# A change to a kernel

A Trainium2 kernel in raw Bass. Each change is traced through the code before it is run; then its result is given, and at the end why.

## The inputs

From the reference program:

~~~python
D_MODEL = 2048
BATCH = 1
SEQ = 256
DEPTH = 2
CHUNK = 64
EXPAND = 2
D_INNER = EXPAND * D_MODEL
HEAD_DIM = 128
N_HEADS = D_INNER // HEAD_DIM
N_LEFT_CHUNKS = 8
BAND = (N_LEFT_CHUNKS + 1) * CHUNK
REL_CLIP = 256
N_REL = 2 * REL_CLIP + 1
Q_BLOCK = 128
N_A_LAYERS = DEPTH // 2
N_B_LAYERS = DEPTH - N_A_LAYERS
EPS = 1e-6
NEG_INF = -1e30
N_META = 16
D_MIX = D_MODEL
CONV_W = D_MIX // 4
CONV_K = 31
HEAD_DIM_2 = 64
N_HEADS_2 = (D_MIX // 2) // HEAD_DIM_2
N_KV = 4
GROUP = N_HEADS_2 // N_KV
ATT_W = N_HEADS_2 * HEAD_DIM_2
KV_W = N_KV * HEAD_DIM_2
WINDOW = 128
BLOCK = 128
ROT_DIM = HEAD_DIM_2 // 4
ROPE_THETA = 500000.0
LRU_W = D_MIX // 4
LRU_HEADS = 8
LRU_HEAD_DIM = LRU_W // LRU_HEADS
LRU_CONV_K = 4
LRU_C = 8.0
IN_WIDTHS = (CONV_W, CONV_W, CONV_W,
             ATT_W, KV_W, KV_W, ATT_W,
             LRU_W, LRU_W)
IN_TOTAL = sum(IN_WIDTHS)
OUT_IN = CONV_W + ATT_W + LRU_W
LN_EPS = 1e-5
DEEPNORM_ALPHA = (2.0 * DEPTH) ** 0.25
NEG_INF_2 = -1e30
def setup_inputs(seed=0):
    out = dict(first_inputs(seed))
    for name, value in second_inputs(seed + 1).items():
        if name != "x":
            out[name + "_2"] = value
    return out
def setup_inputs(seed=0):
    import zlib
    import numpy as np
    out = dict(_drawn_inputs(seed))
    spreads = {}
    factors = {'a_norm': 8.0,
     'a_rel_bias': 8.0,
     'kv_norm': 8.0,
     'f_w': 2.912,
     'b_norm': 8.0,
     'final_norm': 2.888,
     'ln_in_g_2': 2.863,
     'conv_dw_b_2': 8.0,
     'conv_ln_g_2': 52.633,
     'conv_ln_b_2': 52.553,
     'conv_pw_b_2': 38.531,
     'attn_sinks_2': 48.367,
     'lru_conv_b_2': 8.0,
     'lru_ba_2': 200.0,
     'lru_bx_2': 64.0,
     'ln_in_b_2': 4.008}
    for name, (base, spread) in spreads.items():
        noise = np.random.default_rng([zlib.crc32(name.encode()), seed]).standard_normal(out[name].shape)
        drawn = base * np.exp(spread * noise) if base else spread * noise
        out[name] = __import__('jax').numpy.asarray(drawn.astype(out[name].dtype))
    for name, factor in factors.items():
        out[name] = (out[name] * factor).astype(out[name].dtype)
    return out
~~~

## The kernel

This version passes the check below. Parts that the changes do not touch are left out, as marked.

~~~python
from contextlib import ExitStack
import concourse.bass as bass
from concourse import mybir
import itertools
import numpy as np
F32 = mybir.dt.float32
F32R = mybir.dt.float32r
ALU = mybir.AluOpType
ACT = mybir.ActivationFunctionType
AX_X = mybir.AxisListType.X
P = 128
D = 2048
KT = D // P
S = 256
META = 16
T = S + META
# ... lines 17 to 35 left out
DEPTH = 2
HD = 64
HEADS_2 = 16
PAIRS_2 = HEADS_2 // 2
KV_HEADS = 4
ROT = 16
TAPS = 31
CT = 4
# ... lines 44 to 50 left out
U_K, U_V, U_Q, U_PAIR, U_CGATE = 4, 5, 6, 10, 18
N_LRU, N_PW, LAYER_PIECES = 67, 84, 115
O_OUT, LAYER_OUTPUTS = 20, 28
# ... lines 54 to 71 left out
def shape_constants():
    q = np.arange(P)[:, None]
    k = np.arange(P)[None, :]
    parts = {}
    parts["ident"] = (q == k).astype(np.float32)
    parts["ones"] = np.ones((P, P), np.float32)
    parts["tri"] = (q <= k).astype(np.float32)
    head = np.arange(P) % 2
    parts["twice"] = (q == np.arange(4 * META)[None, :] // 2).astype(np.float32)
    parts["head_of"] = np.stack([(head == e).astype(np.float32) for e in range(2)], 1)
    chunked = np.where(k < (q // CHUNK + 1) * CHUNK, 0.0, NEG).astype(np.float32)
    causal = np.where(k <= q, 0.0, NEG).astype(np.float32)
    seen = np.zeros((P, P), np.float32)
    parts["mask_a"] = np.concatenate([chunked, seen, chunked], 1)
    parts["mask_b"] = np.concatenate([causal, seen, causal], 1)
    meta = np.zeros((P, META), np.float32)
    window = np.where(k > q, 0.0, NEG).astype(np.float32)
    parts["mask_2"] = -np.concatenate([meta, causal, meta, window, causal], 1)
    half = ROT // 2
# ... lines 91 to 115 stand in the diff
        columns += a.shape[1]
    return at, np.concatenate(list(parts.values()), 1)
class Region:
    def __init__(self, tensor):
        self.tensor, self.at = tensor, 0
    def take(self, *shape):
        n = int(np.prod(shape))
        flat = self.tensor[:, self.at:self.at + n]
        self.at += n
        assert self.at <= self.tensor.shape[1], self.at
        if len(shape) == 1:
            return flat
        names = "abc"[:len(shape)]
        sizes = {x: s for x, s in zip(names, shape)}
        return flat.rearrange(f"p ({' '.join(names)}) -> p {' '.join(names)}", **sizes)
class Steps:
    def __init__(self, engine, sem):
        self.engine, self.sem, self.base, self.done = engine, sem, 0, 0
# ... lines 134 to 142 left out
def build_program(nc, io, const_at):
    with ExitStack() as ctx:
        def sb(name, shape, dt=F32):
            return ctx.enter_context(nc.sbuf_tensor(name, shape, dt))
        def sem(name):
            return ctx.enter_context(nc.semaphore(name))
# ... lines 149 to 153 left out
        scratch = sb("scratch", [P, 18680])
        consts = sb("consts", [P, 2 * P])
        gains = sb("gains", [P, len(VECTORS) * KT])
        proj = ctx.enter_context(nc.psum_tensor("proj", [P, 4, 512], F32))
        ps_s = ctx.enter_context(nc.psum_tensor("ps_s", [P, 2, 512], F32))
        ps_t = ctx.enter_context(nc.psum_tensor("ps_t", [P, 2, 512], F32))
# ... lines 160 to 171 left out
        part = one.take(2, S)
# ... lines 173 to 188 left out
        before = p_t.rearrange("p a b -> p (a b)")
# ... lines 190 to 198 left out
        two = Region(scratch)
        slots = two.take(28, T)
        val, glu, a_gates = slots[:, 0:4, :], slots[:, 4:8, :], slots[:, 0:8, :]
        c_gates = slots[:, 0:4, :]
        att = slots[:, 8:16, :]
        k_spread = slots[:, 16:20, :]
        lru_r, r_gates = slots[:, 20:24, :], slots[:, 24:28, :]
        lru_t = slots[:, 16:20, :]
        r_pad = two.take(CT, T + 3)
        c_pad = two.take(CT, T + TAPS - 1)
        lru_i, lru_a = r_pad[:, :, 3:3 + T], c_pad[:, :, TAPS - 1:TAPS - 1 + T]
        v_all = two.take(2, KV_HEADS * HD)
        ptm = two.take(T)
# ... lines 212 to 219 stand in the diff
        temp0 = two.at
        s2 = two.take(146 + T, 2)
        pt2 = two.take(2, 384)
        sm_even = two.take(META + 1, 2)
        turn_t = two.take(2, T)
        v_turned_meta = turn_t.rearrange("p a b -> p (a b)")[:, 0:KV_HEADS * HD]
        rc = two.take(CT, T)
        c_mu, c_mean, c_rstd = turn_t[:, 0, :], turn_t[:, 1, :], turn_t[:, 0, :]
        spare = Region(scratch)
        spare.at = temp0
        k_raw = spare.take(2, T)
        v_raw = spare.take(2, T)
        spare.at = temp0
        tanh_2 = [rc, spare.take(CT, T)]
        two.at = max(one.at, two.at)
# ... lines 235 to 261 left out
        def token_rows(first, count):
            return x_res[:, first:first + count, META:T].rearrange("p k (t f) -> p t k f", t=2)
        sides = [operand[:, n * SIDE:(n + 1) * SIDE].rearrange("p (k n) -> p k n", n=RAW_T) for n in range(4)]
        raws = [sides[2 * l:2 * l + 2] for l in range(2)]
        norms = [sides[2 - 2 * l:4 - 2 * l] for l in range(2)]
# ... lines 267 to 272 stand in the diff
        pieces_used = sem("pieces_used")
        half_copied = sem("half_copied")
        proj_free = sem("proj_free")
# ... lines 276 to 290 left out
        root_ready = sem("root_ready")
        mean_ready = sem("mean_ready")
# ... lines 293 to 332 left out
        consts_2_in = sem("consts_2_in")
# ... lines 334 to 353 left out
        glu_fixed = sem("glu_fixed")
        glu_tanh = sem("glu_tanh")
        val_fixed = sem("val_fixed")
        val_ready = sem("val_ready")
        kv_fixed = sem("kv_fixed")
# ... lines 359 to 371 stand in the diff
        neg_max_ready = sem("neg_max_ready")
        exp_2_done = sem("exp_2_done")
# ... lines 374 to 391 left out
        gate_used = sem("gate_used")
# ... lines 393 to 436 left out
        def _(sp):
# ... lines 438 to 449 left out
            for dst, name in ((tri, "tri"), (masks["A"], "mask_a"), (masks["B"], "mask_b")):
                at, n = const_at[name]
                sp.dma_start(dst, c[:, at:at + n]).then_inc(consts_in, 16)
# ... lines 453 to 475 left out
            for phase in phases:
# ... lines 477 to 479 left out
                load_pair(phase, 0, False, first=phase == "B")
# ... lines 481 to 483 left out
                with sp.Fori(0, OUT_N) as j:
                    for half in range(2):
                        load_unit(UNIT0[phase] + UNITS_ATT + 2 * j + half, w_out_of[phase], half * D, j * UNIT_N)
            sp.wait_ge(og_split, 16)
            sp.dma_start(meta_in, io["meta_tokens_2"]).then_inc(meta_landed, 16)
            for l in range(DEPTH):
# ... lines 490 to 497 stand in the diff
            def load_piece(src):
                p = next(next_piece)
# ... lines 500 to 502 left out
            def rows_of(w, chunk, column):
                rows = w[chunk * PK * P:(chunk + 1) * PK * P, column:column + UNIT_N]
                return rows.rearrange("(k p) n -> p k n", p=P)
            for l in range(DEPTH):
                w_in, w_out = io["w_in_2"][l], io["w_out_2"][l]
                for unit, column in enumerate(UNIT_COLUMNS):
                    for chunk in range(PIECES):
                        if unit == 16 and chunk == 3:
# ... lines 511 to 520 left out
                for j in range(2, OUT_N):
                    if l + 1 == DEPTH and j == 4:
                        sp.wait_ge(y_split, 7 * DEPTH)
                        for n, dst in ((0, gain_row), (1, shift_row)):
                            row = io["layer_rows"][l, n * KT:(n + 1) * KT, :].rearrange("(a r) p -> a (r p)", a=1)
                            sp.dma_start(dst, row.to_broadcast([P, D])).then_inc(final_rows_in, 16)
# ... lines 527 to 536 left out
        def _(pool):
            pool.wait_ge(consts_in, 16 * 5)
            for phase in phases:
                if phase == "B":
                    pool.wait_ge(cum_copied, 1)
                with pool.Fori(0, PAIRS) as i:
# ... lines 543 to 553 left out
                    else:
                        for t, cols, keys in ((0, slice(0, P), P), (1, slice(P, 384), S)):
                            m = pool.tensor_tensor(bias[:, :, cols], bias_raw[:, :, 0:keys],
                                                   cum_pair[:, t, :].unsqueeze(2).to_broadcast([P, 2, keys]), ALU.add)
                        m.then_inc(decay_ready, 1)
                        pool.wait_ge(decay_ready, i + 1)
                        m = pool.tensor_tensor(bias, bias, mask.unsqueeze(1).to_broadcast([P, 2, 384]), ALU.add)
                    m.then_inc(bias_ready, 1)
# ... lines 562 to 567 stand in the diff
                pool.tensor_tensor(lru_i, lru_i, rc, ALU.mult).then_inc(lru_ix, 1)
                pool.wait_ge(gate_used, 5 * l + 3)
# ... lines 570 to 575 stand in the diff
            act.sem_inc(o_2_taken, 1)
            def split_hi(unit, s):
                piece = unit * PIECES + s
# ... lines 579 to 581 left out
            def copy_half(last_unit, output, bank):
                act.wait_ge(pieces_used, PIECES * (last_unit + 2))
                act.wait_ge(proj_free, output + 2)
                act.activation(part, proj[:, 2 * bank:2 * bank + 2, S:512], ACT.Copy).then_inc(half_copied, 1)
            def scale_half_values(last_unit, bank):
                act.wait_ge(pieces_used, PIECES * (last_unit + 2))
                for t in range(2):
                    m = act.activation(part[:, t, :], proj[:, 2 * bank + t, S:512], ACT.Copy, scale=rstd_column[:, t:t + 1])
# ... lines 590 to 632 left out
            def pair(phase, i, last, first=False):
# ... lines 634 to 666 left out
                act.activation(p_t, ps_t[:, :, 0:384], ACT.Copy).then_inc(pt_ready, 1)
# ... lines 668 to 679 left out
            def raw_his(l, pairs):
                dst = raws[l][0]
# ... lines 682 to 688 left out
            for phase in phases:
                r = phases.index(phase)
                if phase == "B":
# ... lines 692 to 700 left out
                    act.activation(gate_t, gate_u, ACT.Exp, scale=-1.0).then_inc(gate_exp, 1)
# ... lines 702 to 750 left out
            def hi(count):
                for _ in range(count):
                    p = next(next_hi)
                    s = p % PIECES
                    act.wait_ge(raw_landed[s], 16 * (p // PIECES) + 16)
                    act.wait_ge(pieces_used, p + 1)
                    act.activation(w_hi[:, s], w_raw[:, s], ACT.Copy).then_inc(hi_ready, 1)
            for l in range(DEPTH):
                p0 = PIECE_2 + LAYER_PIECES * l
                o0 = OUTPUT_2 + LAYER_OUTPUTS * l
# ... lines 761 to 768 left out
                def take(unit, dst, scale=1.0, sides=None, cols=slice(0, T)):
                    output = o0 + unit
                    act.wait_ge(pieces_used, p0 + last_piece(unit) + 1 + PIECES)
                    act.wait_ge(proj_free, output + 2)
                    banks = proj[:, 2 * (output % 2):2 * (output % 2) + 2, :]
                    m = act.activation(dst[:, :, cols], banks[:, :, cols], ACT.Copy, scale=scale)
                    if sides is not None:
                        m = act.activation(sides, banks[:, :, T:RAW_T], ACT.Copy, scale=scale)
                    m.then_inc(proj_free, 1)
                def take_raw(unit):
                    dst = k_raw if unit == U_K else v_raw if unit == U_V else slots[:, 2 * unit:2 * unit + 2, :]
# ... lines 780 to 796 left out
                act.activation(ln_mu, ps_s[:, 0, 0:T], ACT.Copy, scale=1.0 / D).then_inc(ln_mu_ready, 1)
# ... lines 798 to 810 left out
                if l == 0:
                    act.wait_ge(rows_landed, 16 * 3 * DEPTH)
                    act.wait_ge(exp_lam_in, 1)
                    act.activation(small[:, 1], small[:, 0], ACT.Exp, scale=-1.0).then_inc(exp_lam, 1)
# ... lines 815 to 835 left out
                act.wait_ge(glu_fixed, l + 1)
# ... lines 837 to 840 left out
                def shift_kv(which, dst):
                    act.wait_ge(kv_fixed, 2 * l + which + 1)
# ... lines 843 to 849 stand in the diff
                hi(1)
                in_hi_of(3)
# ... lines 852 to 858 left out
                for t in range(CT):
                    b = VEC["conv_dw_b"] + t
# ... lines 861 to 874 stand in the diff
                                       scale=-1.0)
                    if l + 1 < DEPTH:
                        m = act.activation(sms[i % 2][0:META, META, :], sinks[0:META, l, head:head + 2], ACT.Copy, scale=-1.0)
                    m.then_inc(sinks_in, 1)
                def exponentials(i):
# ... lines 880 to 882 left out
                    for h in range(2):
                        act.activation(s2[:, 0:145, h], s2[:, 0:145, h], ACT.Exp, bias=neg_max[:, 0, h:h + 1], scale=-1.0,
                                       accum_out=sums_2[:, 0, h:h + 1])
                        m = act.activation(s2[:, 145:418, h], s2[:, 145:418, h], ACT.Exp, bias=neg_max[:, 1, h:h + 1], scale=-1.0,
                                           accum_out=sums_2[:, 1, h:h + 1])
                        if l + 1 < DEPTH:
                            m = act.activation(sm[0:META, :, h], sm[0:META, :, h], ACT.Exp, bias=neg_max[0:META, 2, h:h + 1],
                                               scale=-1.0, accum_out=sums_2[0:META, 2, h:h + 1])
# ... lines 891 to 901 left out
                def copy_turned(i):
# ... lines 903 to 907 left out
                    act.activation(pt2, ps_t[:, :, 0:384], ACT.Copy).then_inc(pt2_ready, 1)
# ... lines 909 to 914 left out
                def copy_head_outputs(i):
                    act.wait_ge(o_2_done, PAIRS_2 * l + i + 1)
                    act.activation(att[:, i, live], ps_t[:, 0, live], ACT.Copy).then_inc(o_2_taken, 1)
                def take_recurrent(t):
# ... lines 919 to 922 left out
                    banks = (ps_s, proj[:, 2 * ((o0 + 17) % 2):2 * ((o0 + 17) % 2) + 2], ps_t, ps_s)[t]
                    for n, dst in ((0, lru_r), (1, lru_i)):
                        column = VEC[("lru_ba", "lru_bx")[n]] + t
                        m = act.activation(dst[:, t, :], banks[:, n, 0:T], ACT.Identity, bias=vec[:, column:column + 1])
                    m.then_inc(lru_taken, 1)
                def hi_of(src, rows, cols=live):
                    act.activation(y_hi[:, rows, cols], src[:, :, cols], ACT.Copy).then_inc(y_hi_ready, 1)
                def gate_tanhs(count, src):
                    if count < 4:
                        act.wait_ge(proj_free, o0 + U_PAIR + 1 + 2 * count + 3)
                    if count > 2:
# ... lines 934 to 939 stand in the diff
                    hi(1)
                    if i >= 1:
                        copy_turned(i - 1)
                    if i == 7:
                        act.wait_ge(c_summed, l + 1)
                        act.activation(c_mu[:, live], conv_sums, ACT.Copy, scale=1.0 / CONV_D).then_inc(c_mu_ready, 1)
                    if i >= 1:
                        copy_turned_meta(i - 1)
                    if i == 2:
                        act.wait_ge(proj_free, o0 + U_PAIR + 1 + 3)
                        w = VEC["lru_conv_w"]
                        for t in range(CT):
                            b = VEC["lru_conv_b"] + t
                            m = act.activation(rc[:, t, :], r_pad[:, t, 0:T], ACT.Identity, scale=vec[:, w + t:w + t + 1],
# ... lines 954 to 966 left out
                    elif i >= 1:
# ... lines 968 to 971 left out
                    if i == 5:
                        act.wait_ge(rc_tap, 4 * l + 4)
                        hi_of(rc, slice(8, 12), slice(0, T))
                    hi(1)
# ... lines 976 to 981 stand in the diff
                    if i == 7:
                        act.wait_ge(lru_c_ready, 1)
                        act.wait_ge(lru_gates, l + 1)
                        act.wait_ge(scores_2_done, PAIRS_2 * l + 8)
                        for t in range(CT):
                            m = act.activation(lru_t[:, t, :], lru_r[:, t, :], ACT.Tanh, scale=lru_c8[:, 0, l, t:t + 1])
                        m.then_inc(lru_tanh, 1)
                        act.wait_ge(c_sq_summed, l + 1)
                        for t in range(CT):
                            m = act.activation(lru_a[:, t, :], lru_r[:, t, :], ACT.Exp, scale=lru_c8[:, 1, l, t:t + 1])
                        m.then_inc(lru_exp, 1)
                        act.wait_ge(lru_ix, l + 1)
                        gate_tanhs(2, a_gates[:, 0:4, :])
                    hi(1)
                    if i < 2:
# ... lines 997 to 1005 stand in the diff
                hi(1)
                copy_turned(7)
                copy_turned_meta(7)
                gate_tanhs(3, a_gates[:, 4:8, :])
# ... lines 1010 to 1015 left out
                hi_of(att[:, 0:4, :], slice(0, 4))
# ... lines 1017 to 1035 left out
                act.wait_ge(gate_used, 5 * l + 4)
                hi_of(conv, slice(12, 16))
                hi(3)
                act.wait_ge(proj_free, o0 + U_CGATE + 1 + 3)
# ... lines 1040 to 1043 left out
                for half in range(2):
                    act.wait_ge(pieces_used, p0 + N_PW + half + 1 + PIECES)
                    banks = (ps_t, ps_s)[half]
# ... lines 1047 to 1052 left out
                for half in range(2):
                    act.wait_ge(y_ready, 4 * l + 3 + half)
# ... lines 1055 to 1060 left out
                def chunk_stats(j):
                    z = token_rows(2 * j, 2)
                    act.wait_ge(proj_free, o0 + O_OUT + j + 3)
# ... lines 1064 to 1074 left out
                for j in range(OUT_N):
# ... lines 1076 to 1079 left out
                    if l + 1 < DEPTH:
                        act.wait_ge(proj_free, o0 + O_OUT + j + 3)
# ... lines 1082 to 1089 left out
            def last_chunk_stats(t):
# ... lines 1091 to 1093 left out
                act.wait_ge(proj_free, o0 + O_OUT + j + 3 + t)
# ... lines 1095 to 1107 left out
        def _(pe):
            pe.sem_inc(pieces_used, PIECES)
            def multiply(unit, bank, rhs, first=True, last=True, chunk_wait=None):
                for s in range(PIECES):
# ... lines 1112 to 1114 left out
                    for kk in range(PK):
                        k = s * PK + kk
                        for t in range(2):
                            cols = slice(t * P, (t + 1) * P)
# ... lines 1119 to 1162 left out
            def pair(phase, i, last, first=False):
# ... lines 1164 to 1174 left out
                multiply(unit + 1, 1, other, chunk_wait=first_wait if first else None)
# ... lines 1176 to 1238 left out
            for phase in phases:
# ... lines 1240 to 1255 left out
                def halves(j, bank, peeled=False, meta=False):
# ... lines 1257 to 1267 left out
                    multiply(unit + 1, bank, gated[:, KT:2 * KT], first=False, chunk_wait=wait)
# ... lines 1269 to 1293 left out
            for l in range(DEPTH):
                o0 = OUTPUT_2 + LAYER_OUTPUTS * l
                raw, norm, y = raws[l], norms[l], ys[l]
                live = slice(0 if l + 1 < DEPTH else META, T)
                conv_sums = proj[:, 2 * ((o0 + U_PAIR + 6) % 2) + 1, live]
                def pieces(output, operand_2, chunks, cols=live, halfway=None, counted=True):
                    bank = 2 * ((o0 + output) % 2)
                    for chunk in chunks:
                        if chunk == 0:
                            pe.wait_ge(proj_free, o0 + output + 1)
                        multiply_piece(proj[:, bank:bank + 2], operand_2, chunk, chunk == 0, chunk == PIECES - 1, cols, halfway,
                                       counted)
# ... lines 1306 to 1317 left out
                for chunk in range(PIECES):
                    pe.wait_ge(raw_split, OUT_N * l + 2 * chunk + 2)
                    pieces(0, raw, (chunk,), slice(0, RAW_T))
                    if chunk == 1:
                        mean_sums()
                pieces(1, raw, (0, 1, 2, 3), slice(0, RAW_T))
                pieces(2, raw, (0, 1, 2), slice(0, RAW_T))
                square_sums()
                pieces(2, raw, (3,), slice(0, RAW_T))
# ... lines 1327 to 1344 stand in the diff
                        for r in range(2):
                            m = pe.transpose(ps_t[:, r, t * P:(t + 1) * P], v_raw[:, t, META + r * P:META + (r + 1) * P], ident)
                    m.then_inc(v_turned, 1)
                def double_meta_values():
# ... lines 1349 to 1386 stand in the diff
                    k = [k_spread[HD * h:HD * h + HD, i // 2, :] for h in range(2)]
                    for h in range(2):
# ... lines 1389 to 1407 left out
                def turn_meta_probabilities(i):
# ... lines 1409 to 1411 left out
                    pe.wait_ge(proj_free, o0 + output + 3)
# ... lines 1413 to 1428 left out
                def recurrent_gates():
                    pe.wait_ge(y_split, 7 * l + 1)
                    pe.wait_ge(neg_max_ready, PAIRS_2 * l + 7)
                    pe.wait_ge(proj_free, o0 + 17 + 1)
                    s = next_split()
                    other = 2 * ((o0 + 17) % 2)
                    for t in range(CT):
                        banks = (ps_s, proj[:, other:other + 2], ps_t, ps_s)[t]
                        if t == 2:
                            pe.wait_ge(o_2_taken, PAIRS_2 * l + 7)
                        if t == 3:
                            pieces(U_PAIR + 6, norm, (3,), counted=False)
                            pe.wait_ge(lru_taken, CT * l + 1)
                        for side in range(2):
                            m = products(banks[:, side, 0:T], s, t, slice(side * P, (side + 1) * P),
# ... lines 1444 to 1447 left out
                for i in range(PAIRS_2):
                    unit = U_PAIR + i
                    cols = live if i >= 2 else slice(0, T)
                    if i == 7:
# ... lines 1452 to 1458 stand in the diff
                    turn_probabilities(i - 1)
                    score(i)
                    if i == 7:
                        pe.wait_ge(conv_tap, TAPS * (l + 1))
                        pe.wait_ge(proj_free, o0 + unit - 1 + 3)
# ... lines 1464 to 1466 left out
                    pieces(unit, norm, (1,), cols, halfway=lambda: turn_meta_probabilities(i - 1))
                    head_values(i - 1)
                    pieces(unit, norm, (2,), cols)
# ... lines 1470 to 1485 left out
                def token_pieces(output, groups):
                    bank = 2 * ((o0 + output) % 2)
                    for group in groups:
                        if group == 0:
                            pe.wait_ge(proj_free, o0 + output + 1)
# ... lines 1491 to 1547 left out
                if l + 1 == DEPTH:
                    output = O_OUT + OUT_N - 1
                    bank = 2 * ((o0 + output) % 2)
                    pe.wait_ge(proj_free, o0 + output + 1)
                    parts = []
# ... lines 1553 to 1572 left out
        def _(dve):
# ... lines 1574 to 1581 left out
            def take_output(output, bank, dst):
                dve.wait_ge(half_copied, output + 1)
                dve.tensor_tensor(dst, proj[:, 2 * bank:2 * bank + 2, 0:S], part, ALU.add).then_inc(proj_free, 1)
# ... lines 1585 to 1614 left out
            def h_los(first, vector, dst, pairs):
                for pair_of_tiles in pairs:
                    dve.wait_ge(h_hi, first + pair_of_tiles + 1)
# ... lines 1618 to 1643 left out
            def gated_lo(r, c):
                dve.wait_ge(og_hi, 8 * r + c + 1)
                chunk = slice(4 * c, 4 * c + 4)
# ... lines 1647 to 1706 left out
            def copy_meta_and_rows():
# ... lines 1708 to 1718 left out
                dve.tensor_copy(tap_columns.rearrange("p l n -> p (l n)"), ps_t[:, 0, 0:DEPTH * CONV_ROWS]).then_inc(rows_copied, 1)
# ... lines 1720 to 1851 left out
            def over(row, n):
                return row.unsqueeze(1).to_broadcast([P, n, row.shape[-1]])
# ... lines 1854 to 1861 left out
            for l in range(DEPTH):
                p0 = PIECE_2 + LAYER_PIECES * l
                o0 = OUTPUT_2 + LAYER_OUTPUTS * l
# ... lines 1865 to 1867 left out
                def centre(c):
# ... lines 1869 to 1875 left out
                    else:
                        chunk = x_res[:, 4 * c:4 * c + 4, :]
# ... lines 1878 to 1884 left out
                def scale(c):
                    chunk = x_res[:, 4 * c:4 * c + 4, :]
                    dve.tensor_tensor(chunk, chunk, over(ln_rstd, 4), ALU.mult).then_inc(ln_scaled, 1)
# ... lines 1888 to 1962 left out
                dve.wait_ge(proj_free, o0 + 3 + 3)
                fix(glu, 2, glu_fixed)
# ... lines 1965 to 1967 left out
                dve.wait_ge(proj_free, o0 + U_K + 3)
                fix(k_raw, U_K, kv_fixed)
                lo(1)
                scale(3)
                lo(1)
# ... lines 1973 to 1988 stand in the diff
                    for r in range(2):
                        dve.tensor_copy(v_all[:, r, :], ps_t[:, r, 0:2 * P]).then_inc(v_all_ready, 1)
                def spread_meta_values():
                    dve.wait_ge(v_meta_doubled, l + 1)
                    doubled = ps_s[0:2 * META, 1, 0:2 * P].rearrange("p (k d) -> p k d", d=HD)
                    for e in range(2):
# ... lines 1995 to 2011 stand in the diff
                        dve.wait_ge(conv_tap, TAPS * l + tap)
                        for t in range(CT):
# ... lines 2014 to 2018 left out
                lo(1)
                dve.wait_ge(glu_tanh, l + 1)
                dve.wait_ge(val_ready, l + 1)
# ... lines 2022 to 2034 stand in the diff
                lo(1)
                copy_values()
                lo(1)
# ... lines 2038 to 2050 stand in the diff
                    n = PAIRS_2 * l + i
                    dve.wait_ge(scores_2_done, n + 1)
                    by_head = s2.rearrange("p c h -> p h c")
                    meta_by_head = sms[i % 2][0:META].rearrange("p c h -> p h c")
                    dve.tensor_tensor(by_head[:, :, 0:144], mask_2[:, 0:144].unsqueeze(1).to_broadcast([P, 2, 144]),
                                      ps_s[:, :, 0:144], ALU.subtract)
                    m = dve.tensor_tensor(by_head[:, :, 146:418], mask_2[:, 144:416].unsqueeze(1).to_broadcast([P, 2, T]),
                                          ps_s[:, :, 144:416], ALU.subtract)
                    if l + 1 < DEPTH:
                        m = dve.tensor_tensor(meta_by_head[:, :, 0:META],
                                              mask_2[0:META, META:2 * META].unsqueeze(1).to_broadcast([META, 2, META]),
# ... lines 2062 to 2069 left out
                def recurrent_taps(tap):
                    w = VEC["lru_conv_w"] + CT * tap
                    dve.wait_ge(rc_tap, 4 * l + tap)
                    for t in range(CT):
                        m = dve.scalar_tensor_tensor(rc[:, t, :], r_pad[:, t, tap:tap + T], vec[:, w + t:w + t + 1], rc[:, t, :],
                                                     ALU.mult, ALU.add)
                    m.then_inc(rc_tap, 1)
                def y_lo_of(count, src, rows, cols=live):
                    dve.wait_ge(y_hi_ready, 7 * l + count)
                    return dve.tensor_tensor(y_lo[:, rows, cols], src[:, :, cols], y_hi[:, rows, cols].bitcast(F32), ALU.subtract)\
                              .then_inc(y_split, 1)
                conv_sums = proj[:, 2 * ((o0 + U_PAIR + 6) % 2) + 1, live]
                def silu_of(count, dst, half):
                    dve.wait_ge(gate_tanh, 5 * l + count)
                    dve.scalar_tensor_tensor(dst[:, :, live], gate_tanh_of[count - 1][:, :, live], 1.0, half[:, :, live], ALU.add, ALU.mult).then_inc(gate_used, 1)
                    dve.wait_ge(gate_used, 5 * l + count)
# ... lines 2086 to 2092 stand in the diff
                    taps_now = TAPS_DURING[3 + i]
                    add_taps(min(1, taps_now))
                    if i == 7:
                        dve.wait_ge(c_mu_ready, l + 1)
                        dve.tensor_tensor(conv[:, :, live], conv[:, :, live], over(c_mu[:, live], CT), ALU.subtract).then_inc(c_centred, 1)
# ... lines 2098 to 2121 left out
                    if i == 7:
                        silu_of(2, a_gates[:, 0:4, :], a_gates[:, 0:4, :])
                        dve.tensor_tensor(att[:, 0:4, live], att[:, 0:4, live], a_gates[:, 0:4, live], ALU.mult).then_inc(y_ready, 1)
# ... lines 2125 to 2135 left out
                dve.tensor_tensor(conv[:, :, live], conv[:, :, live], over(c_rstd[:, live], CT), ALU.mult).then_inc(c_scaled, 1)
# ... lines 2137 to 2158 left out
                for half in range(2):
                    rows = slice(2 * half, 2 * half + 2)
                    dve.wait_ge(pw_taken, 2 * l + half + 1)
# ... lines 2162 to 2196 left out
                for j in range(OUT_N):
# ... lines 2198 to 2203 left out
                    else:
# ... lines 2205 to 2208 left out
                        if j == 5:
                            dve.memset(shift_lhs[0:2], 1.0).then_inc(shift_lhs_ready, 1)
                            dve.wait_ge(final_rows_in, 16 * 3)
                            dve.wait_ge(proj_free, o0 + O_OUT + j + 3)
# ... lines 2213 to 2215 left out
                        if j == 6:
                            dve.wait_ge(proj_free, o0 + O_OUT + j + 3)
# ... lines 2218 to 2222 left out
            def last_rows(t):
# ... lines 2224 to 2226 left out
                dve.wait_ge(proj_free, o0 + O_OUT + last + 2)
# ... lines 2228 to 2230 left out
                dve.wait_ge(proj_free, o0 + O_OUT + last + 3 + t)
# ... lines 2232 to 2291 left out
def layout(inputs):
# ... lines 2293 to 2298 left out
    for g, name in enumerate(("lru_wa_2", "lru_wx_2")):
        w = inputs[name]
        for e in range(2):
            rows, cols = slice(64 * e, 64 * e + 64), slice(P * g + 64 * e, P * g + 64 * e + 64)
# ... lines 2303 to 2318 left out
~~~

## The check

Each version is built for the chip and then run in the instruction-level simulator with its race detector on. The run must end, and the outputs must be finite and agree with the reference within bounds. A version can fail by a data race, a semaphore race, a deadlock, NaN or inf, wrong values, a read of memory that it has not written, or a refusal by the build. The simulator fills memory that was never written with NaN and refuses most reads of bytes that still belong to an earlier tile. The race detector takes semaphore waits and drains, with what follows from them, as order. Queue order serves between TensorE's matmuls and transposes, except in the row-tile case below; on another engine it does not order a compute instruction's write after an earlier compute instruction's read, whatever the distance. It also counts as data races, when nothing orders them, two engines on one PSUM bank and 32-partition quadrant, reads included; two matmuls from different row tiles of one tiling mode into one bank and quadrant; and two Pool instructions in which different Q7 cores both read or both write the same 16 partitions, the cores being counted from each operand's start partition. A wait on an engine's compute instruction covers its earlier compute instructions. Most reads of SBUF or PSUM bytes last written under another tensor's name are refused, padding included.

## Change 1, to the kernel above

~~~diff
--- before.py
+++ after.py
@@ -91,25 +91,11 @@
     inv = (np.float32(500000.0) ** (-np.arange(half, dtype=np.float32) / np.float32(half))).astype(np.float32)
     angle = np.arange(T, dtype=np.float32)[None, :] * inv[:, None]
     cos, sin = np.ones((P, T), np.float32), np.zeros((P, T), np.float32)
-    partner = np.zeros(HD, int)
     for d in range(ROT):
-        partner[d] = d + half if d < half else d - half
         for e in range(2):
             cos[HD * e + d] = np.cos(angle[d % half])
             sin[HD * e + d] = np.sin(angle[d % half]) * (-1.0 if d < half else 1.0)
     parts["cos"], parts["sin"] = cos, sin
-    perm = np.zeros((P, P), np.float32)
-    spread = np.zeros((2, 2, P, P), np.float32)
-    for m in range(P):
-        d = m % HD
-        if d < ROT:
-            perm[HD * (m // HD) + partner[d], m] = 1.0
-        for e in range(2):
-            spread[e, 0, HD * e + d, m] = 1.0
-            if d < ROT:
-                spread[e, 1, HD * e + partner[d], m] = 1.0
-    parts["perm"] = perm
-    parts["spread"] = spread.reshape(4, P, P).transpose(1, 0, 2).reshape(P, 4 * P)
     at, columns = {}, 0
     for name, a in parts.items():
         at[name] = (columns, a.shape[1])
@@ -212,8 +198,6 @@
         two.at = 10752
         mask_2 = two.take(2 * META + 3 * P)
         cos, sin = two.take(T), two.take(T)
-        perm = two.take(P)
-        spread = two.take(4, P)
         twice, head_of = two.take(4 * META), two.take(2)
         conv = two.take(CT, T)
         v_meta = two.take(KV_HEADS, P)
@@ -267,6 +251,7 @@
         ys = raws
         gate_tanh_of = [a_gates[:, 4:8, :], tanh_2[0], tanh_2[0], tanh_2[1], tanh_2[0]]
         conv_squares = lru_a
+        partners = [rc[:, 0:2, :], rc[:, 2:4, :]]
         raw_landed = [sem(f"raw_landed_{s}") for s in range(PIECES)]
         hi_ready = sem("hi_ready")
         pieces_split = sem("pieces_split")
@@ -359,13 +344,12 @@
         kv_ready = sem("kv_ready")
         pads_ready = sem("pads_ready")
         conv_in = sem("conv_in")
-        kv_turned = sem("kv_turned")
-        k_spread_ready = sem("k_spread_ready")
+        partners_landed = [sem(f"partners_landed_{n}") for n in range(2)]
+        k_spread_landed = sem("k_spread_landed")
         v_turned = sem("v_turned")
         v_all_ready = sem("v_all_ready")
         v_meta_copied = sem("v_meta_copied")
         v_meta_doubled = sem("v_meta_doubled")
-        q_turned = sem("q_turned")
         q_rotated = sem("q_rotated")
         sinks_in = sem("sinks_in")
         scores_2_done = sem("scores_2_done")
@@ -490,8 +474,7 @@
                 sp.dma_start(rows_in[0:VEC_ROWS, 0, l, :], io["layer_rows"][l]).then_inc(rows_landed, 16)
                 sp.dma_start(rows_in[0:CONV_ROWS, 1, l, :], io["conv_rows"][l]).then_inc(rows_landed, 16)
                 sp.dma_start(sinks[:, l, :], io["attn_sinks_2"][l:l + 1, :].to_broadcast([P, HEADS_2])).then_inc(rows_landed, 16)
-            for dst, name in ((mask_2, "mask_2"), (cos, "cos"), (sin, "sin"), (perm, "perm"), (twice, "twice"),
-                              (head_of, "head_of"), (spread.rearrange("p a b -> p (a b)"), "spread")):
+            for dst, name in ((mask_2, "mask_2"), (cos, "cos"), (sin, "sin"), (twice, "twice"), (head_of, "head_of")):
                 at, n = const_at[name]
                 sp.dma_start(dst, io["shape_constants"][:, at:at + n]).then_inc(consts_2_in, 16)
             next_piece = itertools.count(PIECE_2)
@@ -562,6 +545,8 @@
             pool.wait_ge(sumsq_ready, 24)
             pool.memset(r_pad[:, :, 0:3], 0.0)
             pool.memset(c_pad[:, :, 0:TAPS - 1], 0.0).then_inc(pads_ready, 1)
+            pool.wait_ge(glu_fixed, 1)
+            pool.memset(rc, 0.0).then_inc(pads_ready, 1)
             for l in range(DEPTH):
                 pool.wait_ge(lru_gates, l + 1)
                 pool.wait_ge(rc_tap, 4 * l + 4)
@@ -570,6 +555,9 @@
                 pool.wait_ge(o_2_taken, PAIRS_2 * l + 9)
                 live = slice(0 if l + 1 < DEPTH else META, T)
                 pool.tensor_tensor(att[:, 4:8, live], att[:, 4:8, live], a_gates[:, 4:8, live], ALU.mult).then_inc(y_ready_pool, 1)
+                if l + 1 < DEPTH:
+                    pool.wait_ge(gate_used, 5 * l + 5)
+                    pool.memset(rc, 0.0).then_inc(pads_ready, 1)
         @block.scalar
         def _(act):
             act.sem_inc(s_added, 1)
@@ -843,7 +831,21 @@
                     for t in range(2):
                         m = act.activation(dst[:, t, :], dst[:, t, :], ACT.Identity, bias=raw_sides[:, U_K + which, t, 1:2])
                     m.then_inc(kv_ready, 1)
+                def fetch_partners(n, tile):
+                    half = ROT // 2
+                    for first in (0, HD):
+                        for to, of in ((first, first + half), (first + half, first)):
+                            act.dma_start(partners[n % 2][to:to + half], tile[of:of + half]).then_inc(partners_landed[n % 2], 16)
+                def spread_keys():
+                    act.wait_ge(q_rotated, 5 * l + 1)
+                    for h in range(2):
+                        for e in range(2):
+                            act.dma_start(k_spread[HD * h:HD * h + HD, e::2, :], k_raw[HD * e:HD * e + HD])\
+                               .then_inc(k_spread_landed, 16)
                 shift_kv(0, k_raw)
+                act.wait_ge(kv_ready, 2 * l + 1)
+                act.wait_ge(pads_ready, l + 2)
+                fetch_partners(0, k_raw)
                 hi(1)
                 affine(3)
                 take_raw(5)
@@ -861,14 +863,24 @@
                     m = act.activation(conv[:, t, live], c_pad[:, t, live], ACT.Identity, scale=tap_columns[:, l, t:t + 1],
                                        bias=vec[:, b:b + 1])
                 m.then_inc(conv_tap, 1)
-                take(U_Q, att[:, 0:2, :], cols=live)
+                def take_queries(j):
+                    take(U_Q + j, att[:, 2 * j:2 * j + 2, :], cols=live)
+                    act.wait_ge(proj_free, o0 + U_Q + j + 3)
+                    if j == 1:
+                        act.wait_ge(q_rotated, 5 * l + 1)
+                    if j >= 2:
+                        act.wait_ge(q_rotated, 5 * l + j)
+                    fetch_partners(j + 1, att[:, 2 * j:2 * j + 2, :])
+                take_queries(0)
                 hi(1)
                 shift_kv(1, v_raw)
-                hi(3)
-                take(U_Q + 1, att[:, 2:4, :], cols=live)
+                hi(2)
+                spread_keys()
+                hi(1)
+                take_queries(1)
                 for j in range(2, 4):
                     hi(4)
-                    take(U_Q + j, att[:, 2 * j:2 * j + 2, :], cols=live)
+                    take_queries(j)
                 def set_sinks(i):
                     head = 2 * i
                     m = act.activation(s2[:, 144:146, :], sinks[:, l, head:head + 2].unsqueeze(1).to_broadcast([P, 2, 2]), ACT.Copy,
@@ -934,6 +946,7 @@
                         act.wait_ge(gate_used, 5 * l + count - 1 - (count > 3))
                     act.activation(gate_tanh_of[count - 1][:, :, live], src[:, :, live], ACT.Tanh).then_inc(gate_tanh, 1)
                 act.wait_ge(v_turned, l + 1)
+                act.wait_ge(k_spread_landed, 16 * 4 * (l + 1))
                 set_sinks(0)
                 for i in range(PAIRS_2):
                     unit = U_PAIR + i
@@ -976,6 +989,8 @@
                     if i == 6:
                         take_recurrent(3)
                         hi(1)
+                        act.wait_ge(gate_used, 5 * l + 1)
+                        take(unit, a_gates[:, 4:6, :], 0.5, cols=live)
                         act.wait_ge(lru_taken, 4 * l + 4)
                         act.activation(lru_r, lru_r, ACT.Sigmoid)
                         act.activation(lru_i, lru_i, ACT.Sigmoid).then_inc(lru_gates, 1)
@@ -997,9 +1012,7 @@
                         take(unit, r_pad[:, 2 * i:2 * i + 2, 3:3 + T])
                     elif i < 4:
                         take(unit, r_gates[:, 2 * i - 4:2 * i - 2, :], 0.5, cols=live)
-                    else:
-                        if i == 6:
-                            act.wait_ge(gate_used, 5 * l + 1)
+                    elif i != 6:
                         take(unit, a_gates[:, 2 * i - 8:2 * i - 6, :], 0.5, cols=live)
                     if i == 4:
                         gate_tanhs(1, r_gates)
@@ -1327,18 +1340,8 @@
                 for unit in range(3, RAW_UNITS):
                     pieces(unit, raw, (0, 1, 2, 3), slice(0, RAW_T))
                 if l == 0:
-                    pe.wait_ge(consts_2_in, 16 * 7)
-                def spread_keys(r):
-                    pe.wait_ge(kv_ready, 2 * l + 1)
-                    if r == 1:
-                        pe.wait_ge(k_spread_ready, KV_HEADS * l + 2)
-                    for e, banks in ((0, ps_s), (1, ps_t)):
-                        for turned_side in range(2):
-                            m = pe.matmul(banks[:, turned_side, 0:T], spread[:, 2 * e + turned_side, :], k_raw[:, r, :],
-                                          start=True, stop=True)
-                        m.then_inc(kv_turned, 1)
+                    pe.wait_ge(consts_2_in, 16 * 5)
                 def turn_values():
-                    pe.wait_ge(k_spread_ready, KV_HEADS * l + 4)
                     pe.wait_ge(kv_ready, 2 * l + 2)
                     for t in range(2):
                         pe.transpose(ps_s[0:META, 0, t * P:(t + 1) * P], v_raw[:, t, 0:META], ident)
@@ -1349,38 +1352,20 @@
                     pe.wait_ge(v_meta_copied, l + 1)
                     pe.matmul(ps_s[0:4 * META, 1, 0:KV_HEADS * HD], twice[0:META, :], v_turned_meta[0:META, :], start=True, stop=True)\
                       .then_inc(v_meta_doubled, 1)
-                def exchange_queries(r, banks):
-                    pe.wait_ge(proj_free, o0 + U_Q + r + 3)
-                    if r == 0:
-                        pe.wait_ge(v_all_ready, 3 * l + 3)
-                    if r >= 2:
-                        pe.wait_ge(q_rotated, 4 * l + r - 1)
-                    for e in range(2):
-                        m = pe.matmul(banks[:, e, live], perm, att[:, 2 * r + e, live], start=True, stop=True)
-                    m.then_inc(q_turned, 1)
                 for chunk in range(PIECES):
                     pe.wait_ge(in_split, 4 * l + chunk + 1)
                     pieces(U_Q, norm, (chunk,))
-                    if chunk == 1:
-                        spread_keys(0)
-                pieces(U_Q + 1, norm, (0, 1))
-                spread_keys(1)
-                pieces(U_Q + 1, norm, (2, 3))
+                pieces(U_Q + 1, norm, (0, 1, 2, 3))
                 pieces(U_Q + 2, norm, (0,))
                 turn_values()
                 pieces(U_Q + 2, norm, (1,))
                 double_meta_values()
-                pieces(U_Q + 2, norm, (2,))
-                exchange_queries(0, ps_s)
-                pieces(U_Q + 2, norm, (3,))
-                pieces(U_Q + 3, norm, (0,))
-                exchange_queries(1, ps_t)
-                pieces(U_Q + 3, norm, (1, 2))
-                exchange_queries(2, ps_s)
-                pieces(U_Q + 3, norm, (3,))
+                pieces(U_Q + 2, norm, (2, 3))
+                pieces(U_Q + 3, norm, (0, 1, 2, 3))
                 def score(i):
-                    pe.wait_ge(q_rotated, 4 * l + (3 if i == 0 else 4))
-                    pe.wait_ge(k_spread_ready, KV_HEADS * l + KV_HEADS)
+                    pe.wait_ge(q_rotated, 5 * l + i // 2 + 2)
+                    pe.wait_ge(k_spread_landed, 16 * 4 * (l + 1))
+                    pe.wait_ge(v_all_ready, 3 * l + 3)
                     if i == 7:
                         pe.wait_ge(lru_taken, CT * l + 4)
                     q = [att[HD * h:HD * h + HD, i, :] for h in range(2)]
@@ -1452,7 +1437,6 @@
                         pe.wait_ge(lru_taken, CT * l + 2)
                     pieces(unit, norm, (0,), cols)
                     if i == 0:
-                        exchange_queries(3, ps_t)
                         score(0)
                         pieces(unit, norm, (1, 2, 3), cols)
                         continue
@@ -1973,16 +1957,12 @@
                 fix(val, 0, val_fixed)
                 lo(2)
                 in_lo_of(3)
-                def rotate_keys(r):
-                    for e, banks in ((0, ps_s), (1, ps_t)):
-                        kv = 2 * r + e
-                        dve.wait_ge(kv_turned, 4 * l + kv + 1)
-                        if kv:
-                            dve.wait_ge(k_spread_ready, 4 * l + kv)
-                        dve.tensor_tensor(k_spread[:, kv, :], banks[:, 0, 0:T], cos, ALU.mult)
-                        step(dve.tensor_tensor(turn_t[:, 0, :], banks[:, 1, 0:T], sin, ALU.mult))
-                        dve.tensor_tensor(k_spread[:, kv, :], k_spread[:, kv, :], turn_t[:, 0, :], ALU.add)\
-                           .then_inc(k_spread_ready, 1)
+                def rotate(n, tile, scale, cols):
+                    part = partners[n % 2][:, :, cols]
+                    dve.wait_ge(partners_landed[n % 2], 16 * 4 * ((3, 2)[n % 2] * l + n // 2 + 1))
+                    dve.scalar_tensor_tensor(tile, tile, scale, over(cos[:, cols], 2), ALU.mult, ALU.mult)
+                    step(dve.scalar_tensor_tensor(part, part, scale, over(sin[:, cols], 2), ALU.mult, ALU.mult))
+                    dve.tensor_tensor(tile, tile, part, ALU.add).then_inc(q_rotated, 1)
                 def copy_values():
                     dve.wait_ge(v_turned, l + 1)
                     dve.tensor_copy(v_turned_meta[0:META], ps_s[0:META, 0, 0:2 * P]).then_inc(v_meta_copied, 1)
@@ -1995,17 +1975,8 @@
                         m = dve.tensor_scalar(v_meta[0:2 * META, :, HD * e:HD * e + HD], doubled, head_of[0:2 * META, e:e + 1],
                                               None, ALU.mult)
                     m.then_inc(v_all_ready, 1)
-                def rotate_queries(r, banks):
-                    dve.wait_ge(q_turned, 4 * l + r + 1)
-                    if r:
-                        dve.wait_ge(q_rotated, 4 * l + r)
-                    else:
-                        dve.wait_ge(k_spread_ready, KV_HEADS * l + KV_HEADS)
-                    q = att[:, 2 * r:2 * r + 2, live]
-                    dve.scalar_tensor_tensor(q, q, HD ** -0.5, over(cos[:, live], 2), ALU.mult, ALU.mult)
-                    step(dve.scalar_tensor_tensor(turn_t[:, :, live], banks[:, :, live], HD ** -0.5, over(sin[:, live], 2),
-                                                  ALU.mult, ALU.mult))
-                    dve.tensor_tensor(q, q, turn_t[:, :, live], ALU.add).then_inc(q_rotated, 1)
+                def rotate_queries(r):
+                    rotate(r + 1, att[:, 2 * r:2 * r + 2, live], HD ** -0.5, live)
                 taps_done = [1]
                 def add_taps(count):
                     for tap in range(taps_done[0], taps_done[0] + count):
@@ -2022,13 +1993,12 @@
                 dve.wait_ge(pads_ready, 1)
                 dve.scalar_tensor_tensor(c_pad[:, :, TAPS - 1:TAPS - 1 + T], glu, 1.0, val, ALU.add, ALU.mult).then_inc(conv_in, 1)
                 if l == 0:
-                    dve.wait_ge(consts_2_in, 16 * 7)
-                rotate_keys(0)
+                    dve.wait_ge(consts_2_in, 16 * 5)
                 lo(1)
                 dve.wait_ge(proj_free, o0 + U_V + 3)
                 fix(v_raw, U_V, kv_fixed)
                 lo(2)
-                rotate_keys(1)
+                rotate(0, k_raw, 1.0, slice(0, T))
                 add_taps(1)
                 lo(2)
                 add_taps(1)
@@ -2038,13 +2008,13 @@
                 spread_meta_values()
                 add_taps(TAPS_DURING[0] - 2)
                 lo(1)
-                rotate_queries(0, ps_s)
+                rotate_queries(0)
                 lo(1)
                 add_taps(TAPS_DURING[1])
                 lo(1)
-                rotate_queries(1, ps_t)
+                rotate_queries(1)
                 lo(2)
-                rotate_queries(2, ps_s)
+                rotate_queries(2)
                 lo(1)
                 add_taps(TAPS_DURING[2])
                 def score_maxima(i):
@@ -2086,7 +2056,7 @@
                 for i in range(PAIRS_2):
                     if i == 0:
                         lo(1)
-                        rotate_queries(3, ps_t)
+                        rotate_queries(3)
                     score_maxima(i)
                     if i >= 1:
                         lo(1)
~~~

### Trace

1. Hunks in order.
- Constants `perm` and `spread` leave `parts`; `ident`, `cos`, `sin` stay.
- `two` loses 128 + 512 columns, so `conv`, `v_meta` and `temp0` move down by 640.
- `partners` become the two halves of `rc`.
- Semaphores `kv_turned`, `k_spread_ready`, `q_turned` go; `partners_landed` (two) and `k_spread_landed` come.
- `consts_2_in` now expects five transfers.
- Pool zeroes `rc` once per layer, on `pads_ready`.
- ScalarE issues partner copies and key-spreading DMAs, and `take_queries` replaces plain takes; it also waits for `k_spread_landed` before the sinks, and takes unit 16 earlier.
- TensorE loses `spread_keys` and `exchange_queries`; `score` gets new waits.
- VectorE gets one `rotate`, in place, five `q_rotated` per layer.

2. Addresses. From `two.at = 10752`: mask_2 to 11168, cos and sin to 11712, twice and head_of to 11778, conv to 12866, v_meta to 13378 = temp0. s2 ends 14214, pt2 14982, sm_even 15016, turn_t 15560, rc 16648. The constants' DMAs now cover 10752 to 11778, inside the old 10752 to 12418, so these DMAs add no new early write. `two.at = max(one.at, two.at)` keeps later takes clear of region `one`. k_raw is temp0 + 0..544 and v_raw + 544..1088: both lie under s2 and pt2, neither under rc.

3. Is the rotation right? The copies fill partitions 0..7 from 8..15, 8..15 from 0..7, and the same from 64. `sin` is negative for d < 8, as the removed permutation assumed. All other partitions have sin = 0 and cos = 1, but 0 times NaN would be NaN. `pool.memset(rc, 0.0)` supplies finite bytes there, and in-place products leave zeros. Queries get `HD ** -0.5` in both terms, keys 1.0. Values agree.

4. Spreading. `k_spread[HD*h:..., e::2, :]` takes kv = e and e + 2 from `k_raw[HD*e:...]`, shape [64, 2, 272] on both sides. The old index was kv = 2r + e with tile r: identical. Four DMAs give 64 per layer, matching `16 * 4 * (l + 1)`.

5. Partner counts. Parity 0 serves n = 0, 2, 4; parity 1 serves n = 1, 3. The wait is 64 * ((3,2)[n%2]*l + n//2 + 1): layer 0 gives 64, 64, 128, 128, 192; layer 1, n = 0, gives 256 = 64 * 4. Could two groups be in flight on one semaphore? n = 2 is issued after `q_rotated` 5l+1, n = 3 after 5l+2, n = 4 after 5l+3; each follows the VectorE wait on that parity's previous group. The full count is then unambiguous, as the Trainium skill's DMA page demands.

6. Who wrote what the copies read? k_raw: ScalarE waits its own `kv_ready` 2l+1 before issuing. Queries: it waits `proj_free` o0+U_Q+j+3, the increment of that take. Rotate overwrites the tile only after the copies landed. In layer 1 the takes write only columns 16..271 while the copy reads all 272; the first 16 hold what was written there earlier. `pads_ready` 3 covers Pool's multiply among the earlier writers, and the result of that read is unused.

7. rc ownership. Layer 0: Pool waits `glu_fixed` 1, a VectorE increment late in the layer, behind earlier work on this scratch. ScalarE waits `pads_ready` l+2 = 2 before n = 0. Layer 1: Pool waits `gate_used` 5, the last reader of `tanh_2[0]`. Pool's own read of rc in `lru_ix` precedes it, and queue order would not serve; but `act.wait_ge(lru_ix, l + 1)` stands before tanh 2, whose silu leads to `gate_used`. Ordered.

8. ScalarE rewrites rc at i == 2 with the first recurrent tap, while rotation n = 4 used its first half. No direct `q_rotated` 5l+5 wait is printed. VectorE runs rotate_queries(3) before score_maxima(0); the probability turn for pair 0 depends on that maximum, and ScalarE's `copy_turned(0)` at i == 1 follows that turn. The exact waits are in omitted lines, but the data chain needs them. No hole shows.

9. s2 over k_raw and v_raw. `set_sinks(0)` follows `v_turned` and `k_spread_landed`. score_maxima(0) writes s2 after `scores_2_done`, and TensorE scored only after `k_spread_landed`. k_spread overwrites lru_t bytes in layer 1, but its DMA follows `q_rotated` 6, behind all VectorE work of layer 0.

10. PSUM. turn_values lost its `k_spread_ready` wait on ps_s and ps_t. Nothing of keys is there now; the norm sums' readers precede: `in_split` 4l+4 covers VectorE's earlier reads, `kv_ready` 2l+2 covers ScalarE's. score(0) writes ps_s, last read by spread_meta_values: `v_all_ready` 3l+3 (two copies plus one) closes it. ps_t's value reads are under the same count.

11. Which rotation does score need? Pair i lies in query tile i//2, rotation n = i//2 + 1, count 5l + i//2 + 2. i = 0: 2; i = 3: 3; i = 7: 5. Exact.

12. Deadlock. Piece indices from the old TensorE placements: VectorE splits 31, fixes v, splits 32 and 33, rotates keys, splits 34..36, copies values, splits 37, spreads the meta values, splits 38, rotates n = 1, splits 39, 40, rotates n = 2, splits 41, 42, rotates n = 3, splits 43; then 44 and n = 4. ScalarE before spread_keys has made at least hi 30. If hi runs ahead by two to four, hi 32 to 34 needs piece 28 to 30 used, all split before the key rotation. n = 1 is issued before spread_keys. take_queries(1) needs piece 31, split before the key rotation, and count 5l+1, after n = 0. take_queries(2) needs 35 and count 5l+2, both available once n = 1 ends. take_queries(3) needs 39 and 5l+3; n = 3 was issued earlier. n = 4 is issued before the loop. No cycle.

13. Unit 16's earlier take. It needs all its pieces: TensorE runs `pieces(U_PAIR + 6, norm, (3,), counted=False)` before the t == 3 gate products, which take_recurrent(3) already consumed; the combined piece increment is in omitted lines. `gate_used` 5l+1 needs tanh 1 from i == 4. The only work displaced behind it is the sigmoids and a single `hi(1)`. The place of silu_of(1) is not printed; since the old take needed it before i == 7 too, only dependence on `lru_gates` or on that `hi(1)` could close a cycle, and nothing printed shows either. Destination slots 4:6 are guarded by the same gate_used wait as before.

14. Legality. Five transfers match `16 * 5` on both engines. DMAs are same-dtype SBUF copies on ScalarE's queue. Rotate's SBUF inputs all start at partition 0, and `step` separates the products from the sum. Pool's memset targets SBUF.

15. Weighing. Every printed new edge closes; omitted waits around i == 2 and unit 16 leave residual risk. The riskiest new access is the partner DMA into rc against its former users, closed by `act.wait_ge(pads_ready, l + 2)` and the `q_rotated` waits. The forecast is a pass.

Verdict before the run: it passes the check (chance of passing: 82 in 100).

### Result

The version passed the check. It also gave the right result on a Trainium2 chip.

## Why change 1 passed

A near version failed with a data race:

~~~text
RaceCondition: Single-core race (core 0)
WRITE(scratch) without proper synchronization with prior op WRITE(scratch) which is Pool instruction #150, but this WRITE is only synchronized with Pool instructions through #148.
Prior Instruction I-1216 :  PL Memset out=[dt.float32@scratch_set+15560:[[18680, 128], [1, 1088]]] mode=Const constant=0 
Current Instruction I-2460 : ACT Activation wait:S[mean_ready]>=3 out=[dt.float32@scratch_set+15362:[[18680, 128], [1, 258]]] in=[dt.float32@scratch_set+15104:[[18680, 128], [1, 258]], 0, 1, 0] func=ActivationFunctionType.Sqrt  update:S[root_ready]++1
~~~

From that version to this one:

~~~diff
--- before.py
+++ after.py
@@ -545,6 +545,7 @@
             pool.wait_ge(sumsq_ready, 24)
             pool.memset(r_pad[:, :, 0:3], 0.0)
-            pool.memset(rc, 0.0)
             pool.memset(c_pad[:, :, 0:TAPS - 1], 0.0).then_inc(pads_ready, 1)
+            pool.wait_ge(glu_fixed, 1)
+            pool.memset(rc, 0.0).then_inc(pads_ready, 1)
             for l in range(DEPTH):
                 pool.wait_ge(lru_gates, l + 1)
@@ -844,5 +845,5 @@
                 shift_kv(0, k_raw)
                 act.wait_ge(kv_ready, 2 * l + 1)
-                act.wait_ge(pads_ready, l + 1)
+                act.wait_ge(pads_ready, l + 2)
                 fetch_partners(0, k_raw)
                 hi(1)
@@ -946,4 +947,5 @@
                     act.activation(gate_tanh_of[count - 1][:, :, live], src[:, :, live], ACT.Tanh).then_inc(gate_tanh, 1)
                 act.wait_ge(v_turned, l + 1)
+                act.wait_ge(k_spread_landed, 16 * 4 * (l + 1))
                 set_sinks(0)
                 for i in range(PAIRS_2):
~~~

The version holds because the early zeroing of `rc` is held back until VectorE reaches the gate fix. With `perm` and `spread` gone, `rc` occupies columns 15560 to 16648 of `scratch`. In the near version `pool.memset(rc, 0.0)` followed only `pool.wait_ge(sumsq_ready, 24)`. The message shows the result: memset I-1216 writes 1088 columns from 15560, while ScalarE's Sqrt I-2460 writes 258 columns from 15362, up to 15620. They share 60 columns, and the Sqrt knows Pool only through #148, not #150.

This version adds `pool.wait_ge(glu_fixed, 1)` and gives the memset its own `pads_ready` increment. `act.wait_ge(pads_ready, l + 2)` then keeps the partner DMAs behind it. The Sqrt waits on `mean_ready` at 3 and signals `root_ready`, so it looks like a normalisation step, presumably ahead of the gate fix. The lines carrying `root_ready` on to VectorE are left out, so that link is likely, supported by the clean run.

The rule, two engines writing the same bytes with no semaphore between them, comes from the message and the stated check.

The near diff also adds a `k_spread_landed` wait before `set_sinks(0)`, because s2 lies over `k_raw`, which the spreading DMAs read. The message does not concern that pair, and its absence alone is not run.

The trace in hindsight. The forecast was right. Step 7 decided it, by finding the `glu_fixed` gate before the memset, though it named no earlier access and rested on unseen lines. Its words "a VectorE increment late in the layer" are false: `fix(glu, 2, glu_fixed)` comes early, before `fix(k_raw, U_K, kv_fixed)`, and it must come before the key rotation, since `fetch_partners(0, k_raw)` waits for `pads_ready` 2. The step 2 sum is confirmed by the message: `rc` starts at 15560 and holds 1088 columns. Step 5's counts (256 for layer 1, n = 0) and step 11's (2, 3, 5) recount correctly. Steps 8, 12 and 13 leaned partly on left-out lines; the clean run settles their doubts about `rc` at `i == 2`, a cycle, and the earlier take of unit 16.

To carry over. When a change moves a tile inside a shared scratch and adds an early clear of it, compute the new column range and find which earlier phase's tiles it overlaps. Then check that the clear waits for their last access and that the first new user waits for an increment that covers the clear, on it or on a later compute instruction of its engine.
